# A change to a kernel

A Trainium2 kernel in raw Bass. Each change is traced through the code before it is run; then its result is given, and at the end why.

## The inputs

From the reference program:

~~~python
D_MODEL = 1024
BATCH = 1
SEQ = 512
DEPTH = 1
CHUNK = 64
MIX_WIDTH = D_MODEL
A_HEADS = 8
A_KV_HEADS = 2
A_HEAD_DIM = 64
A_WIDTH = A_HEADS * A_HEAD_DIM
WINDOW = 128
WINDOW_CHUNKS = max(1, round(WINDOW / CHUNK))
B_HEADS = 4
B_KEY_DIM = 128
B_VAL_DIM = 128
B_WIDTH = B_HEADS * B_VAL_DIM
ROPE_BASE = 10000.0
GN_EPS = 1e-5
REL_BUCKETS = 32
REL_MAX_DIST = 128
N_GROUPS = 4
EXPERTS_PER_GROUP = 4
N_EXPERTS = N_GROUPS * EXPERTS_PER_GROUP
TOP_K_IN_GROUP = 2
D_EXPERT = 512
RMS_EPS = 1e-6
IN_SPLITS = [A_WIDTH, A_KV_HEADS * A_HEAD_DIM, A_KV_HEADS * A_HEAD_DIM,
             B_HEADS * B_KEY_DIM, B_HEADS * B_KEY_DIM, B_WIDTH, B_WIDTH]
IN_COLS = sum(IN_SPLITS)
kernel_name = "hymba_swa_sink_retention_hier_moe"
_drawn_inputs = setup_inputs
def setup_inputs(seed: int = 0) -> dict:
    key = jax.random.key(seed)
    ks = jax.random.split(key, 17)
    f = jnp.float32
    nrm = lambda k, shape, s: jax.random.normal(k, shape, f) * s
    return {
        "x": nrm(ks[0], (BATCH, SEQ, D_MODEL), 1.0),
        "norm1_g": 1.0 + nrm(ks[1], (DEPTH, D_MODEL), 0.01),
        "w_in": nrm(ks[2], (DEPTH, D_MODEL, IN_COLS), D_MODEL ** -0.5),
        "attn_sinks": nrm(ks[3], (DEPTH, A_HEADS), 0.5),
        "rel_bias": nrm(ks[4], (REL_BUCKETS, A_HEADS), 0.5),
        "ret_gn_g": 1.0 + nrm(ks[5], (DEPTH, B_WIDTH), 0.01),
        "w_out": nrm(ks[6], (DEPTH, MIX_WIDTH, D_MODEL), MIX_WIDTH ** -0.5),
        "norm2_g": 1.0 + nrm(ks[7], (DEPTH, D_MODEL), 0.01),
        "router_group_w": nrm(ks[8], (DEPTH, D_MODEL, N_GROUPS), D_MODEL ** -0.5),
        "router_group_b": nrm(ks[9], (DEPTH, N_GROUPS), 0.01),
        "router_expert_w": nrm(ks[10], (DEPTH, D_MODEL, N_EXPERTS), D_MODEL ** -0.5),
        "router_expert_b": nrm(ks[11], (DEPTH, N_EXPERTS), 0.01),
        "w_gate": nrm(ks[12], (DEPTH, N_EXPERTS, D_MODEL, D_EXPERT), D_MODEL ** -0.5),
        "w_up": nrm(ks[13], (DEPTH, N_EXPERTS, D_MODEL, D_EXPERT), D_MODEL ** -0.5),
        "w_down": nrm(ks[14], (DEPTH, N_EXPERTS, D_EXPERT, D_MODEL), D_EXPERT ** -0.5),
        "final_norm_g": 1.0 + nrm(ks[15], (D_MODEL,), 0.01),
    }
def setup_inputs(seed=0):
    import zlib
    import numpy as np
    out = dict(_drawn_inputs(seed))
    spreads = {}
    factors = {'norm1_g': 3.044,
     'attn_sinks': 64.0,
     'ret_gn_g': 5.344,
     'norm2_g': 4.455,
     'router_group_b': 36.768,
     'router_expert_b': 16.765,
     'final_norm_g': 32.846}
    for name, (base, spread) in spreads.items():
        noise = np.random.default_rng([zlib.crc32(name.encode()), seed]).standard_normal(out[name].shape)
        drawn = base * np.exp(spread * noise) if base else spread * noise
        out[name] = __import__('jax').numpy.asarray(drawn.astype(out[name].dtype))
    for name, factor in factors.items():
        out[name] = (out[name] * factor).astype(out[name].dtype)
    return out
~~~

## The kernel

This version passes the check below. Parts that the changes do not touch are left out, as marked.

~~~python
from contextlib import ExitStack
import math
import numpy as np
import concourse.bass as bass
from concourse import mybir
P = 128
ALU = mybir.AluOpType
ACT = mybir.ActivationFunctionType
F32 = mybir.dt.float32
F32R = mybir.dt.float32r
I32 = mybir.dt.int32
BF16 = mybir.dt.bfloat16
AX_X = mybir.AxisListType.X
D = 1024
S = 512
T = S // P
KD = D // P
CHUNK = 64
A_HEADS, A_DIM = 8, 64
# ... lines 20 to 29 left out
WIN = 3 * CHUNK
GRAN = 2048
SEG = 512
NA, NB, NO = 3, 8, 4
N1 = NA + NB + NO
RING1, RING2, SPLIT = 4, 12, 3
PER_E = 6
# ... lines 37 to 43 stand in the diff
O_QA, O_KA, O_VA = 8192, 10240, 10752
O_QKB, O_VB, O_GB, O_MIX = 11264, 13312, 14336, 15360
O_BIAS, O_DECAY, O_ROT = 19456, 20992, 22016
O_P, O_PT = 22528, 23552
O_XG = 24576
O_SCM, O_TMP, O_COS, O_GN = 24576, 25856, 26368, 26880
O_GAIN = 26624
# ... lines 51 to 88 left out
def build(nc, x, norm1_g, w_in, attn_sinks, rel_bias, ret_gn_g, w_out, norm2_g, rg_w, rg_b, re_w, re_b,
          w_gate, w_up, w_down, final_g, table, out):
    ctx = ExitStack()
    with ctx:
# ... lines 93 to 98 left out
        def sem(name):
            return ctx.enter_context(nc.semaphore(name))
        def dram(name, shape, dt):
            return nc.dram_tensor(name, shape, dt, kind="Internal").ap()
        hi_ring, _ = sb("hi_ring", SPLIT * GRAN, F32R)
        lo_ring, _ = sb("lo_ring", SPLIT * GRAN, F32R)
        act_hi, at_hi = sb("act_hi", 4096, F32R)
        act_lo, at_lo = sb("act_lo", 4096, F32R)
        res, _ = sb("res", T * D)
# ... lines 108 to 121 left out
        y_buf = [nc.alloc_sbuf_tensor_at("y0", [P, D], F32, offset=at_hi + 2560 * 4),
                 nc.alloc_sbuf_tensor_at("y1", [P, D], F32, offset=at_lo + 2560 * 4)]
        silu_g = nc.alloc_sbuf_tensor_at("silu_g", [P, F], F32, offset=at_hi + 3584 * 4)
        hid = nc.alloc_sbuf_tensor_at("hid", [P, F], F32, offset=at_lo + 3584 * 4)
        ps = ctx.enter_context(nc.psum_tensor("ps", [P, 8, 512], F32))
        def region(o, n):
            return arena[:, o:o + n]
        ident = keep[:, C_IDENT:C_IDENT + P]
# ... lines 130 to 142 left out
        bias = region(O_BIAS, A_HEADS * WIN).rearrange("p (h j) -> p h j", h=A_HEADS)
        decay = region(O_DECAY, 1024).rearrange("p (h j) -> p h j", h=B_HEADS)
        rot = [region(O_ROT, 512), region(O_MIX + 2 * D, 512)]
# ... lines 146 to 153 left out
        prob_t = [[region(O_PT, 512), region(O_PT + 512, 512)],
                  [region(O_MIX + b * D + 512, 512) for b in range(2)]]
# ... lines 156 to 159 left out
        h_buf = [region(o, D) for o in (O_P, O_PT, O_QKB, O_QKB + D)]
        gain_rows = region(O_ROT, P)
        gain_cols = over[:, T * N_LOGITS:T * N_LOGITS + 2 * KD].bitcast(F32)
        gain1_col, gain2_col = gain_cols[:, 0:KD], gain_cols[:, KD:2 * KD]
        h2_buf = [region(O_XG, D), region(O_XG + D, D)]
        gain2 = region(O_GAIN, D)
        x2t = [region(O_P, D).rearrange("p (k s) -> p k s", k=KD),
               region(O_PT, D).rearrange("p (k s) -> p k s", k=KD)]
        x_rows = h2_buf
        sentinel = region(O_MIX, 256).bitcast(I32)
# ... lines 170 to 175 stand in the diff
        pick = [v[:, F:2 * F].rearrange("p (t s) -> p t s", t=T) for v in (act_hi, act_lo)]
        last_t = (act_hi[:, 0:F].rearrange("p (k s) -> p k s", k=KF), act_lo[:, 0:F].rearrange("p (k s) -> p k s", k=KF))
        last_y = [(act_hi[:, o:o + D], act_lo[:, o:o + D]) for o in (D, 2560)]
        joined = [region(10 * GRAN + i * D, D) for i in range(2)]
        res_t = res[:, :].rearrange("p (t d) -> p t d", t=T)
        ht_hi = act_hi[:, :].rearrange("p (k s) -> p k s", k=KD)
        ht_lo = act_lo[:, :].rearrange("p (k s) -> p k s", k=KD)
        xt = [(act_hi[:, b * D:(b + 1) * D].rearrange("p (k s) -> p k s", k=KD),
               act_lo[:, b * D:(b + 1) * D].rearrange("p (k s) -> p k s", k=KD)) for b in range(2)]
        hid_t = (act_hi[:, 2 * D:2 * D + F].rearrange("p (k s) -> p k s", k=KF),
                 act_lo[:, 2 * D:2 * D + F].rearrange("p (k s) -> p k s", k=KF))
# ... lines 187 to 190 left out
        sum_sq, rms, eps = stat[:, 0:12], stat[:, 12:24], stat[:, 44:46]
# ... lines 192 to 204 left out
        h2_dram = dram("h2_dram", (S, D), F32)
        y_dram = dram("y_dram", (2 * S, D), F32)
        meta_dram = dram("meta_dram", (S * E, 4), I32)
        x_v = x.rearrange("b (t p) d -> t p (b d)", p=P)
        out_v = out.rearrange("b (t p) d -> t p (b d)", p=P)
        w_in_v = w_in.rearrange("a (k p) n -> p (a k) n", p=P)
        w_out_v = w_out.rearrange("a (k p) n -> p (a k) n", p=P)
        w_out_heads = w_out.rearrange("a (k p) n -> p (a k) n", p=A_DIM)
        w_gate_v = w_gate.rearrange("a e (k p) n -> (a e) p k n", p=P)
        w_up_v = w_up.rearrange("a e (k p) n -> (a e) p k n", p=P)
        w_down_v = w_down.rearrange("a e (k p) n -> (a e) p k n", p=P)
# ... lines 216 to 221 stand in the diff
        w1_in = [sem(f"w1_in{s}") for s in range(RING1)]
        first_in = [sem(f"first_in{k}") for k in range(4)]
        w2_in = [sem(f"w2_in{s}") for s in range(RING2)]
        hi_done, lo_done, mm_done = sem("hi_done"), sem("lo_done"), sem("mm_done")
        sq_done, root_done, h_ready, h_turned, h_hi, h_lo = (sem(n) for n in ("sq_done", "root_done", "h_ready", "h_turned", "h_hi", "h_lo"))
        qkv_copied, v_turned, va_copied = sem("qkv_copied"), sem("v_turned"), sem("va_copied")
        dve_step, act_step = sem("dve_step"), sem("act_step")
# ... lines 229 to 246 left out
        sent_set, sent_out, meta_set, meta_sent = (
            sem(n) for n in ("sent_set", "sent_out", "meta_set", "meta_sent"))
        rows_in = [sem("rows_in0"), sem("rows_in1")]
        y_sent = [sem("y_sent0"), sem("y_sent1")]
        x_turned, x_hi, x_lo = sem("x_turned"), sem("x_hi"), sem("x_lo")
        silu_ready, hid_ready, hid_turned, hid_hi, hid_lo = (
            sem(n) for n in ("silu_ready", "hid_ready", "hid_turned", "hid_hi", "hid_lo"))
# ... lines 254 to 260 stand in the diff
        tokens_set, pick_ready, placed = sem("tokens_set"), sem("pick_ready"), sem("placed")
        idx_ready, x3_ready, pool_passed = sem("idx_ready"), sem("x3_ready"), sem("pool_passed")
        unit_passed = sem("unit_passed")
        over_set, ov_w, ov_info, ov_rows, ov_sent, ov_pe, ov_act, ov_dve = (
            sem(n) for n in ("over_set", "ov_w", "ov_info", "ov_rows", "ov_sent", "ov_pe", "ov_act", "ov_dve"))
        ov_xt = region(6 * GRAN, D).rearrange("p (k s) -> p k s", k=KD)
        ov_ht = region(7 * GRAN, F).rearrange("p (k s) -> p k s", k=KF)
        ov_row = region(8 * GRAN, 4).bitcast(I32)
# ... lines 269 to 289 left out
        def raw(slot):
            return arena[:, slot * GRAN:(slot + 1) * GRAN]
        def slot1(g):
            return g % RING1
        def hi(g):
            return hi_ring[:, (g % SPLIT) * GRAN:(g % SPLIT + 1) * GRAN]
        def lo(g):
            return lo_ring[:, (g % SPLIT) * GRAN:(g % SPLIT + 1) * GRAN]
        def raw_of(g):
            return raw(slot1(g)) if g < N1 else raw((g - N1) % RING2)
        def piece_views(g, piece):
            c = slice(piece * SEG, (piece + 1) * SEG)
            return raw_of(g)[:, c], hi(g)[:, c], lo(g)[:, c]
        def gains(g, piece):
            if g >= NA + NB:
                return [(slice(0, SEG), None)]
# ... lines 306 to 308 left out
            return [(slice(0, SEG), gain1_col[:, k:k + 1])]
        def as_chunks(ap, n=SEG):
# ... lines 311 to 313 left out
        def _(sp):
            def load_x(t):
                sp.dma_start(res_t[:, t, :], x_v[t]).then_inc(x_in[t], 16)
            def load1(g):
                if g >= RING1:
                    sp.wait_ge(lo_done, split_value(g - RING1))
                dst = raw(slot1(g))
                if g == 0:
                    for k in range(4):
                        sp.dma_start(as_chunks(dst)[:, k, :], w_in_v[:, k, 0:512]).then_inc(first_in[k], 16)
# ... lines 324 to 327 left out
                elif g == 2:
                    src = w_in_v[:, :, 512:768]
                    dst = as_chunks(dst, 256)
                elif g < NA + NB:
# ... lines 332 to 334 left out
                    for i in range(2):
                        sp.dma_start(as_chunks(dst)[:, :, 256 * i:256 * (i + 1)],
                                     src[:, :, c0 + 512 * i:c0 + 512 * i + 256]).then_inc(w1_in[slot1(g)], 16)
                    return
                else:
                    half, cols = (g - NA - NB) % 2, (g - NA - NB) // 2
                    if half == 0:
                        for kv in range(2):
                            sp.dma_start(as_chunks(dst)[kv * A_DIM:(kv + 1) * A_DIM, :, :],
# ... lines 344 to 348 left out
                sp.dma_start(dst, src).then_inc(w1_in[slot1(g)], 16)
            load_x(0)
            sp.dma_start(ident, table[:, C_IDENT:C_IDENT + P]).then_inc(ident_in, 16)
# ... lines 352 to 355 left out
            sp.dma_start(keep[:, P:C_KEEP], table[:, P:C_KEEP]).then_inc(keep_in, 16)
            for g in range(2, N1):
                load1(g)
            def load_expert(kind, e, half, slot):
                w = {"g": w_gate_v, "u": w_up_v}
                if kind == "d":
                    sp.dma_start(as_chunks(raw(slot), 2 * SEG), w_down_v[e][:, 2 * half:2 * half + 2, :]).then_inc(w2_in[slot], 16)
                else:
                    sp.dma_start(as_chunks(raw(slot)), w[kind][e][:, 4 * half:4 * half + 4, :]).then_inc(w2_in[slot], 16)
# ... lines 365 to 368 left out
            for n in range(RING2):
                kind, e = ("g", 0) if n < 2 else (kind_of(n), expert_shift(n))
                if n < RING1:
                    sp.wait_ge(lo_done, split_value(N1 - RING1 + (n - N1) % RING1))
                elif n == RING1:
                    sp.wait_ge(m_turned, T)
                    sp.wait_ge(m_lo, T)
                elif n == O_P // GRAN:
                    sp.wait_ge(lg_ready, 2 * T)
                if n == RING2 - 4:
                    sp.wait_ge(rows_in[0], 16)
                if n in (RING1 + 1, RING1 + 3):
                    sp.wait_ge(h2_out[(n - RING1) // 2], 16)
                load_expert(kind, e, n % 2, n)
            with sp.Fori(1, E // 2 - 1) as q:
                for s in range(RING2):
                    sp.wait_ge(lo_done, q * RING2 + (split_value(N1 + s + RING2) - 2 * RING2))
                    load_expert(kind_of(s), q * 2 + expert_shift(s), s % 2, s)
            for s in range(RING2):
                sp.wait_ge(lo_done, split_value(N1 + N2 - 2 * RING2 + s))
# ... lines 389 to 393 left out
            def load_unit(r, e, c):
                for half in range(2):
                    for i, w in enumerate((w_gate_v, w_up_v)):
                        sp.dma_start(as_chunks(raw(2 * i + half)), w[bass.ds(e, 1), :, 4 * half:4 * half + 4, :]
                                     .rearrange("e p k n -> (e p) k n")).then_inc(ov_w, 16)
                    sp.dma_start(as_chunks(raw(4 + half), 2 * SEG), w_down_v[bass.ds(e, 1), :, 2 * half:2 * half + 2, :]
                                 .rearrange("e p k n -> (e p) k n")).then_inc(ov_w, 16)
            def load_rows():
                for t in range(T):
                    for k in range(2):
# ... lines 404 to 411 stand in the diff
        def _(pool):
            for i, g in enumerate((norm1_g, norm2_g)):
                pool.dma_start(gain_rows[KD * i:KD * (i + 1), :], bass.AP(g.tensor, 0, [[P, KD], [1, P]])).then_inc(gain_rows_in, 16)
            pool.dma_start(bucket[0:REL_BUCKETS, :], table[0:REL_BUCKETS, C_BUCKET:C_END]).then_inc(rel_in, 16)
            pool.dma_start(rel_w[0:REL_BUCKETS, :], rel_bias).then_inc(rel_in, 16)
            nc.gpsimd.memset(sentinel, NO_ROW).then_inc(sent_set, 1)
# ... lines 418 to 425 left out
            pool.wait_ge(x_in[T - 1], 16)
# ... lines 427 to 434 left out
            pool.dma_start(bias, bass.AP(skew_dram.tensor, REL_ZERO - CHUNK,
# ... lines 436 to 446 left out
            pool.dma_start(gain2, bass.AP(norm2_g.tensor, 0, [[0, P], [1, D]])).then_inc(gain_in, 16)
            def index_records(i, t0, t1):
                pool.wait_ge(hot_ready, i)
                for f in range(2):
                    nc.gpsimd.tensor_tensor(records[:, :, t0:t1, :, f], pair_tiles[:, :, t0:t1, :],
                                            index_tiles[:, :, t0:t1, f:f + 1].to_broadcast([P, 2, t1 - t0, E]),
                                            ALU.mult).then_inc(index_ready, 1)
# ... lines 454 to 467 left out
            pool.dma_start(gain2, bass.AP(final_g.tensor, 0, [[0, P], [1, D]])).then_inc(gain_in, 16)
# ... lines 469 to 548 left out
            def add_slabs():
                for b in range(2):
                    pool.wait_ge(y_sent[b], 16 * (E // 2 - 1))
                for k in range(2):
                    for t in range(T):
                        if k:
                            pool.wait_ge(y_in[t], 16)
# ... lines 556 to 567 stand in the diff
                if g == 0:
                    act.wait_ge(first_in[piece], 16)
                elif piece == 0:
                    if g < N1:
                        act.wait_ge(w1_in[slot1(g)], w1_value(g))
                    else:
                        act.wait_ge(w2_in[g - N1], 16)
                    if g >= SPLIT:
                        act.wait_ge(mm_done, used_value(g - SPLIT))
                if g == 0 and piece == 0:
                    act.wait_ge(gains_set, 1)
                src, dst, _ = piece_views(g, piece)
                for cols, gain in gains(g, piece):
                    if gain is None:
                        ins = nc.scalar.activation(dst, src, ACT.Copy)
                    elif g == 2:
                        ins = nc.scalar.activation(dst[:, cols], src[:, cols], ACT.Copy, scale=gain)
                    else:
                        ins = nc.scalar.activation(dst, src, ACT.Copy, scale=gain)
# ... lines 587 to 602 stand in the diff
            def square_x(t):
                act.wait_ge(x_in[t], 16)
                root_mean_square(t, hi(2))
            def turned_hi(t, b):
                act.wait_ge(h_turned, T * b + t + 1)
# ... lines 608 to 616 stand in the diff
            square_x(2)
            square_x(3)
            split_piece(0, 3)
            turned_hi(2, 0)
            turned_hi(3, 0)
            for t in range(T):
                turned_hi(t, 1)
            for piece in range(4):
                split_piece(1, piece)
            for piece in range(4):
                split_piece(2, piece)
            def softmax_exp(u):
# ... lines 629 to 631 left out
                for hh in range(4):
                    row = prob[kv][:, hh // 2, hh % 2, w0:]
                    nc.scalar.activation(row, row, ACT.Exp, bias=neg_max[kv][:, hh:hh + 1],
                                         accum_out=p_sum[kv][:, hh:hh + 1]).then_inc(exp_done, 1)
# ... lines 636 to 644 left out
            def mix_hi(part, tiles=range(T)):
                if part == 0:
                    act.wait_ge(mm_done, tile_value(NA + NB - 2, T - 1))
                for t in tiles:
                    if part:
                        act.wait_ge(m_turned, t + 1)
                        rows = ps[:, 4 + t, :]
                    else:
                        act.wait_ge(mix_a, t + 1)
                        rows = mix[:, t, 0:512]
                    nc.scalar.activation(ht_hi[:, 4 * part:4 * part + 4, t * P:(t + 1) * P],
                                         rows.rearrange("p (k s) -> p k s", k=4), ACT.Copy).then_inc(m_hi, 1)
            def copy_x2(half, t):
                act.wait_ge(x2_turned, T * half + t + 1)
                if t >= 2:
                    act.wait_ge(lg_ready, T * half + t - 1)
                nc.scalar.copy(x2t[t % 2][:, 4 * half:4 * half + 4, :],
                               ps[:, 4 + t % 2, :].rearrange("p (k s) -> p k s", k=4)).then_inc(x2_copied, 1)
# ... lines 663 to 673 stand in the diff
                else:
                    act.wait_ge(half_done, t + 1)
                    nc.scalar.activation(rms[:, T + t:T + t + 1], total, ACT.Sqrt, bias=half_mean[:, t:t + 1],
                                         scale=1.0 / D).then_inc(root_done, 1)
            for g, t in STEPS:
                k = (g - NA) * T + t
                if g == 1:
# ... lines 681 to 713 left out
                if k in RET_VALUE_SLOTS:
                    act.wait_ge(gn_var, RET_VALUE_SLOTS.index(k) + 1)
                    nc.scalar.activation(gn_r, bn_mv[:, :, 1], ACT.Sqrt, bias=eps[:, 1:2]).then_inc(gn_root, 1)
# ... lines 717 to 731 left out
                if g < N1 - 1:
                    split_piece(g + 2, t)
            for piece in range(4):
                split_piece(N1 + 1, piece)
# ... lines 736 to 739 left out
            nc.scalar.activation(stat[:, 47:48], eps[:, 0:1], ACT.Silu)
# ... lines 741 to 749 left out
            def step(b, e, q, first=False, last_two=False):
# ... lines 751 to 770 left out
                for a in range(2):
# ... lines 772 to 775 left out
                    nc.scalar.activation(y_buf[b][:, a * 512:(a + 1) * 512], ps[:, 2 + a, :], ACT.Copy,
                                         scale=row_info[:, 4 * b + 2:4 * b + 3].bitcast(F32)).then_inc(y_scaled, 1)
# ... lines 778 to 793 left out
            for i in range(2):
# ... lines 795 to 797 left out
                for a in range(2):
# ... lines 799 to 802 left out
                    nc.scalar.activation(last_y[i][0][:, a * 512:(a + 1) * 512], ps[:, 2 + 2 * i + a, :], ACT.Copy,
                                         scale=row_info[:, 4 * i + 10:4 * i + 11].bitcast(F32)).then_inc(last_hi, 1)
            def copy_unit(r, e, c):
# ... lines 806 to 812 left out
                nc.scalar.activation(y_buf[0][:, :].rearrange("p (a n) -> p a n", a=2), ps[:, 2:4, :], ACT.Copy,
                                     scale=ov_row[:, 2:3].bitcast(F32)).then_inc(ov_act, 1)
            def roots(last_tile):
                load_root_table()
                for t in range(T if last_tile is None else T - 1):
                    act.wait_ge(x3_ready, t + 1)
                    root_mean_square(2 * T + t, raw(6))
                if last_tile is None:
                    return
                for a in range(2):
                    act.wait_ge(placed, T + a)
                    act.wait_ge(sq_done, 4 * T - 1 + a)
                    total = sum_sq[:, 3 * T - 1:3 * T] if a else half_sq[:, 0:1]
                    nc.scalar.activation(raw(6)[:, a * 512:(a + 1) * 512], last_tile[:, a, :], ACT.Square,
                                         accum_out=total).then_inc(sq_done, 1)
                    act.wait_ge(sq_done, 4 * T + a)
                    if a == 0:
                        nc.scalar.activation(half_mean[:, 0:1], total, ACT.Identity, bias=eps[:, 0:1],
                                             scale=1.0 / D).then_inc(half_done, 1)
                act.wait_ge(half_done, T + 1)
                nc.scalar.activation(rms[:, 3 * T - 1:3 * T], total, ACT.Sqrt, bias=half_mean[:, 0:1],
                                     scale=1.0 / D).then_inc(root_done, 1)
            long_lists(act, copy_unit, after=lambda: roots(None), otherwise=lambda: roots(ps[:, 4:6, :]))
        @block.vector
        def _(dve):
# ... lines 838 to 842 left out
            def split_piece(g, piece):
                dve.wait_ge(hi_done, 4 * g + piece + 1)
                src, src_hi, dst = piece_views(g, piece)
                for cols, gain in gains(g, piece):
                    if gain is None:
                        ins = nc.vector.tensor_tensor(dst, src, src_hi.bitcast(F32), ALU.subtract)
                    elif g == 2:
                        ins = nc.vector.scalar_tensor_tensor(dst[:, cols], src[:, cols], gain, src_hi[:, cols].bitcast(F32),
                                                             ALU.mult, ALU.subtract)
                    else:
                        ins = nc.vector.scalar_tensor_tensor(dst, src, gain, src_hi.bitcast(F32), ALU.mult, ALU.subtract)
                ins.then_inc(lo_done, 1)
            def inv_rms(c):
                dve.wait_ge(root_done, c + 1)
                step_done(nc.vector.reciprocal(rms[:, c:c + 1], rms[:, c:c + 1]))
            def row_lo(dst, bank, src_hi, ready, wait, done):
# ... lines 859 to 864 stand in the diff
                inv_rms(t)
                nc.vector.tensor_scalar(h_buf[t], res_t[:, t, :], rms[:, t:t + 1], None, ALU.mult).then_inc(h_ready, 1)
# ... lines 867 to 879 stand in the diff
            norm1(2)
            dve.wait_ge(rel_mm, 1)
            nc.vector.tensor_copy(rel_tab[0:A_HEADS, :], ps[0:A_HEADS, 6, 0:REL_LEN]).then_inc(rel_copied, 1)
            norm1(3)
            split_piece(0, 3)
            turned_lo(2, 0)
            turned_lo(3, 0)
            for t in range(T):
                turned_lo(t, 1)
            for g in range(1, 3):
                for piece in range(4):
                    split_piece(g, piece)
# ... lines 892 to 894 left out
            def window_mask():
                dve.wait_ge(bias_in, 16)
                step_done(nc.vector.memset(bias[0:CHUNK, :, 2 * CHUNK:], -1e30))
                step_done(nc.vector.memset(bias[CHUNK:P, :, 0:CHUNK], -1e30))
            def softmax_logits(u):
# ... lines 900 to 905 left out
                for half in range(2):
                    sc = ps[:, 4 + half, 0:2 * WIN].rearrange("p (h j) -> p h j", h=2)
                    ins = nc.vector.scalar_tensor_tensor(
                        prob[kv][:, :, half, CHUNK + j0:], sc[:, :, j0:], A_DIM ** -0.5,
                        bias_pairs[:, half, 2 * kv:2 * kv + 2, j0:], ALU.mult, ALU.add)
# ... lines 911 to 915 left out
                step_done(nc.vector.tensor_scalar(top, top, -1.0, None, ALU.mult))
                nc.vector.tensor_tensor(sink_d[kv], sinks[:, heads], top, ALU.add).then_inc(logit_ready, 1)
            def softmax_denom(u):
# ... lines 919 to 923 left out
                rows = prob[kv][:, :, :, w0:]
                nc.vector.tensor_tensor(rows, rows, r_denom[kv].rearrange("p (i a) -> p i a", a=2).unsqueeze(3)
                                        .to_broadcast([P, 2, 2, 2 * P - w0]), ALU.mult).then_inc(p_scaled, 1)
# ... lines 927 to 931 left out
            def rotate(n):
# ... lines 933 to 945 left out
                nc.vector.tensor_tensor(own.rearrange("p (h c) -> p h c", c=64), v8, cs, ALU.mult)
                step_done(nc.vector.tensor_tensor(rot_b.rearrange("p (h c) -> p h c", c=64), v8, sn, ALU.mult))
                nc.vector.tensor_tensor(ra[:, :, 0, :], ra[:, :, 0, :], rb[:, :, 1, :], ALU.subtract)
                nc.vector.tensor_tensor(ra[:, :, 1, :], ra[:, :, 1, :], rb[:, :, 0, :], ALU.add).then_inc(rot_ready, 1)
            def retention_mask(i):
# ... lines 951 to 954 left out
                for kt in range(T):
                    bank, c0 = ((4, 0), (5, 0), (6, 0), (6, 256))[kt]
                    near = min(2, T - kt) * P
                    ins = nc.vector.tensor_tensor(scm[:, SCM_OFF[kt]:SCM_OFF[kt] + near], ps[:, bank, c0:c0 + near],
                                                  decay[:, i, 0:near], ALU.mult)
                    for far in range(2, T - kt):
                        ins = nc.vector.scalar_tensor_tensor(
                            scm[:, SCM_OFF[kt] + far * P:SCM_OFF[kt] + (far + 1) * P],
                            ps[:, bank, c0 + far * P:c0 + (far + 1) * P], gamma_p ** (far - 1),
                            decay[:, i, P:2 * P], ALU.mult, ALU.mult)
                ins.then_inc(scm_ready, 1)
            def retention_out(i):
# ... lines 967 to 979 left out
                for t in range(T):
                    ins = nc.vector.tensor_scalar(dst[:, t, :], o[:, t, :], bn_mv[:, t, 0:1], gn_r[:, t:t + 1],
                                                  ALU.subtract, ALU.mult)
                step_done(ins)
                nc.vector.tensor_tensor(dst, dst, gb[:, :, (i % 2) * B_DIM:(i % 2 + 1) * B_DIM],
                                        ALU.mult).then_inc(mix_b, 1)
            def mix_lo(part, tiles=range(T)):
                for t in tiles:
                    rows = ps[:, 4 + t, :] if part else mix[:, t, 0:512]
                    dve.wait_ge(m_hi, T * part + t + 1)
                    nc.vector.tensor_tensor(ht_lo[:, 4 * part:4 * part + 4, t * P:(t + 1) * P],
                                            rows.rearrange("p (k s) -> p k s", k=4),
                                            ht_hi[:, 4 * part:4 * part + 4, t * P:(t + 1) * P].bitcast(F32),
                                            ALU.subtract).then_inc(m_lo, 1)
            def norm2(t):
                inv_rms(T + t)
                if t == 0:
                    dve.wait_ge(gain_in, 16)
                if t >= 2:
                    dve.wait_ge(h2_out[t % 2], 16)
                nc.vector.scalar_tensor_tensor(h2_buf[t % 2], res_t[:, t, :], rms[:, T + t:T + t + 1], gain2,
                                               ALU.mult, ALU.mult).then_inc(h2_ready, 1)
# ... lines 1002 to 1015 left out
            def gate(t0, t1):
# ... lines 1017 to 1019 left out
                for t in range(t0, t1):
                    ins = nc.vector.scalar_tensor_tensor(lg[:, t, :, :].rearrange("p g j -> p (g j)"),
                                                         ps[:, 6, t * N_LOGITS:(t + 1) * N_LOGITS], rms[:, T + t:T + t + 1],
                                                         rbias[:, :], ALU.mult, ALU.add)
# ... lines 1024 to 1031 left out
                for t in range(t0, t1):
                    ins = nc.vector.scalar_tensor_tensor(
                        standing[:, t, :, :], beaten[:, t, 0, :].unsqueeze(2).to_broadcast([P, N_GROUPS, PER_GROUP]), 4.0,
                        beaten[:, t, 1:, :], ALU.mult, ALU.add)
# ... lines 1036 to 1044 left out
            def find_ranks(t0, t1, ahead):
# ... lines 1046 to 1049 left out
                step_done(nc.vector.tensor_tensor(picked[:, :, cols], pair_hot[:, :, cols],
                                                  ahead.unsqueeze(1).to_broadcast([P, 2, (t1 - t0) * E]), ALU.mult))
# ... lines 1052 to 1056 left out
            for g, t in STEPS:
                k = (g - NA) * T + t
                if k == 0:
                    dve.wait_ge(rw_in, 32)
                    nc.vector.tensor_tensor(rw_v, rw_v, gain2_col.unsqueeze(2).to_broadcast([P, KD, N_LOGITS]),
                                            ALU.mult).then_inc(rw_scaled, 1)
# ... lines 1063 to 1071 left out
                    step_done(nc.vector.tensor_scalar(later, later, 0.0, -2.0 ** -100, ALU.is_gt, ALU.mult))
# ... lines 1073 to 1081 left out
                if g in VG_LAST:
                    pair = VG_LAST.index(g)
                    if pair:
                        dve.wait_ge(silu_done, pair * T + t + 1)
                        nc.vector.tensor_tensor(gb[:, t, :], gb[:, t, :], gn_g[:, 256 * pair:256 * pair + 256],
                                                ALU.mult).then_inc(g_ready, 1)
                if k == SILU_SLOT + 1:
                    dve.wait_ge(silu_done, T)
                    nc.vector.tensor_tensor(gb, gb, gn_g[:, 0:256].unsqueeze(1).to_broadcast([P, T, 256]),
                                            ALU.mult).then_inc(g_ready, T)
# ... lines 1092 to 1104 left out
                if g in (N1 - 3, N1 - 1):
                    cols = (g - N1 + 3) // 2
                    dve.wait_ge(mm_done, tile_value(g, t))
                    v = res_t[:, t, cols * 512:cols * 512 + 512]
# ... lines 1109 to 1111 left out
                if g < N1 - 1:
                    split_piece(g + 2, t)
# ... lines 1114 to 1137 left out
            step_done(nc.vector.tensor_tensor(diff_tiles, diff_tiles, lg[:, :, 1:, :], ALU.mult))
            nc.vector.tensor_reduce(ratio, top_diff.rearrange("p (t e) -> p t e", t=T), AX_X, ALU.add).then_inc(gate_d, 1)
            for piece in range(4):
                split_piece(N1 + 1, piece)
# ... lines 1142 to 1149 left out
            step_done(nc.vector.scalar_tensor_tensor(w_den, ratio, 1.0, g_sum, ALU.add, ALU.mult))
            step_done(nc.vector.reciprocal(weight_kt[:, 0, :], w_den))
            step_done(nc.vector.tensor_tensor(weight_kt[:, 1, :], weight_kt[:, 0, :], ratio, ALU.mult))
            step_done(nc.vector.tensor_copy(weight_hi, weight_flat))
            step_done(nc.vector.tensor_tensor(weight_lo, weight_flat, weight_hi.bitcast(F32), ALU.subtract))
            for f, part in ((2, weight_hi), (3, weight_lo)):
                nc.vector.tensor_tensor(records[:, :, :, :, f], pair_tiles,
                                        part.bitcast(F32).rearrange("p (k t) -> p k t", k=2).unsqueeze(3)
                                        .to_broadcast([P, 2, T, E]),
                                        ALU.mult).then_inc(weights_set, 1)
# ... lines 1160 to 1164 left out
            step_done(nc.vector.tensor_tensor(picked, pair_hot, slot_base.unsqueeze(1).to_broadcast([P, 2, T * E]),
                                              ALU.mult))
            step_done(nc.vector.tensor_reduce(place_kt, picked_kt, AX_X, ALU.add))
            step_done(nc.vector.scalar_tensor_tensor(place_kt, rank_kt, float(E), place_kt, ALU.mult, ALU.add))
# ... lines 1169 to 1186 left out
            def step(b, e, last=False):
                for c in range(PER_E):
                    split(e * PER_E + 4 + c, (4 + PER_E * b + c) % RING2)
                    if c == 1:
                        dve.wait_ge(silu_ready, e + 1)
                        dve.wait_ge(mm_done, e * PER_E + used_value(N1 + 3))
                        nc.vector.tensor_tensor(hid[:, :], silu_g[:, :], ps[:, 1, :], ALU.mult).then_inc(hid_ready, 1)
# ... lines 1194 to 1205 left out
            nc.vector.tensor_tensor(hid[:, :], silu_g[:, :], ps[:, 1, :], ALU.mult).then_inc(hid_ready, 1)
# ... lines 1207 to 1209 left out
            def last_rows_lo(i):
                if i:
                    dve.wait_ge(y_sent[1], 16 * (E // 2 - 1))
                for a in range(2):
                    cols = slice(a * 512, (a + 1) * 512)
                    dve.wait_ge(last_hi, 2 * i + a + 1)
                    nc.vector.scalar_tensor_tensor(last_y[i][1][:, cols], ps[:, 2 + 2 * i + a, :],
                                                   row_info[:, 4 * i + 10:4 * i + 11].bitcast(F32),
                                                   last_y[i][0][:, cols].bitcast(F32), ALU.mult, ALU.subtract
# ... lines 1219 to 1223 left out
                                            None, ALU.add).then_inc(tokens_set, 1)
            dve.wait_ge(tokens_set, 2 * T)
            for i in range(2):
                nc.vector.tensor_tensor(pick[i], order.unsqueeze(1).to_broadcast([P, T, P]),
                                        tokens[:, i * T:(i + 1) * T].unsqueeze(2).to_broadcast([P, T, P]),
                                        ALU.is_equal).then_inc(pick_ready, 1)
            last_rows_lo(0)
# ... lines 1231 to 1245 stand in the diff
                    ins = nc.vector.scalar_tensor_tensor(v, v, r_rms, gain2, ALU.mult, ALU.mult)
                else:
                    ins = nc.vector.scalar_tensor_tensor(v.rearrange("p (a n) -> p a n", a=2), rows, r_rms,
                                                         gain2.rearrange("p (a n) -> p a n", a=2), ALU.mult, ALU.mult)
                ins.then_inc(o_final, 1)
            def join_last():
                last_rows_lo(1)
                dve.wait_ge(last_lo, 4)
                for i in range(2):
                    y_hi, y_lo = (v.bitcast(F32) for v in last_y[i])
                    nc.vector.tensor_tensor(joined[i], y_hi, y_lo, ALU.add).then_inc(last_joined, 1)
            def finish():
                for t in range(T + 1):
                    if t < T:
                        v = res_t[:, t, :]
                        dve.wait_ge(y_in[t], 32)
# ... lines 1262 to 1270 stand in the diff
                dve.wait_ge(y_in[t], 32)
                dve.wait_ge(placed, t + 1)
                nc.vector.tensor_tensor(v, v, ps[:, PLACE_BANKS[t]:PLACE_BANKS[t] + 2, :], ALU.add).then_inc(x3_ready, 1)
            def finish_with_last():
# ... lines 1275 to 1281 stand in the diff
                norm_out(3, ps[:, 4:6, :])
            long_lists(dve, gate_unit, first=join_last, after=finish, otherwise=finish_with_last)
        @block.tensor
        def _(pe):
            def triple(dst, a_hi, a_lo, b_hi, b_lo, start, stop):
                nc.tensor.matmul(dst, a_hi, b_hi, start=start, stop=False)
                nc.tensor.matmul(dst, a_hi, b_lo, start=False, stop=False)
                return nc.tensor.matmul(dst, a_lo, b_hi, start=False, stop=stop)
            def turn(bank, blocks):
                for i, blk in enumerate(blocks):
                    ins = nc.tensor.transpose(ps[:, bank, i * P:(i + 1) * P], blk, ident)
                return ins
            def keep_clock(n, bank):
                w = hi(N1)
                for _ in range(n):
# ... lines 1297 to 1303 stand in the diff
                    pe.wait_ge(h_lo, t + 1)
                turn(4 + t, [h_buf[t][:, (4 * b + i) * P:(4 * b + i + 1) * P] for i in range(4)]).then_inc(h_turned, 1)
            def first_block(half, k):
                tok = slice(half * 2 * P, (half + 1) * 2 * P)
                w_hi, w_lo = (as_chunks(v)[:, k, :] for v in (hi(0), lo(0)))
                pe.wait_ge(lo_done, k + 1)
                for t in range(T):
                    cols = slice(t * P, (t + 1) * P)
                    ins = triple(ps[:, t, tok], w_hi[:, cols], w_lo[:, cols], ht_hi[:, k, tok], ht_lo[:, k, tok],
# ... lines 1313 to 1324 stand in the diff
            first_block(0, 0)
            pe.wait_ge(rel_in, 32)
            nc.tensor.matmul(ps[0:A_HEADS, 6, 0:REL_LEN], rel_w[0:REL_BUCKETS, :], bucket[0:REL_BUCKETS, :],
                             start=True, stop=True).then_inc(rel_mm, 1)
            first_block(0, 1)
            first_block(0, 2)
            pe.wait_ge(rel_copied, 1)
            turn_h(2, 0)
            pe.wait_ge(gains_set, 1)
            turn_h(3, 0)
            first_block(0, 3)
            turn_h(0, 1)
            turn_h(1, 1)
# ... lines 1338 to 1340 left out
            turn_h(2, 1)
            turn_h(3, 1)
            first_block(1, 2)
            first_block(1, 3)
            def scores(u):
# ... lines 1346 to 1351 left out
                for hh in range(4):
                    a, c = hh % 2, (hh // 2) * WIN
                    rows = slice(a * A_DIM, (a + 1) * A_DIM)
                    ins = nc.tensor.matmul(ps[:, 4 + a, c + j0:c + WIN], qa_t[rows, 2 * kv + hh // 2, t * P:(t + 1) * P],
                                           (ka_t if a == kv else ka_s)[rows, keys], start=True, stop=True)
# ... lines 1357 to 1372 left out
            def values(t):
# ... lines 1374 to 1377 left out
                for b in range(b0, 2):
                    for kv in range(2):
                        rows = slice(kv * A_DIM, (kv + 1) * A_DIM)
                        ins = nc.tensor.matmul(ps[rows, VALUE_BANKS[t], :], va[:, t - 1 + b, rows], prob_t[kv][b],
                                               start=(b == b0), stop=(b == 1))
                ins.then_inc(o_ready, 1)
            def turn_rot(n):
# ... lines 1385 to 1387 left out
                elif n < T + 2:
# ... lines 1389 to 1422 left out
            def turn_x2(n):
# ... lines 1424 to 1427 left out
                turn(4 + t % 2, [res_t[:, t, (4 * half + i) * P:(4 * half + i + 1) * P] for i in range(4)]
# ... lines 1429 to 1441 left out
            def tile_product(g, t):
# ... lines 1443 to 1452 left out
                elif g == 2:
# ... lines 1454 to 1458 left out
                else:
# ... lines 1460 to 1462 left out
                    elif g in (5, 9):
                        pe.wait_ge(rot_ready, (g - 5) + t + 1)
                    elif g == 7:
                        pe.wait_ge(gate_copied, t + 1)
                    elif g == N1 - 4:
                        pe.wait_ge(m_lo, t + 1)
                        pe.wait_ge(silu_done, T + t + 1)
                    elif g == N1 - 3:
                        pe.wait_ge(m_lo, T + t + 1)
                    elif g == N1 - 2:
# ... lines 1473 to 1648 left out
            def place_last():
# ... lines 1650 to 1669 left out
                for a in range(2):
                    nc.tensor.matmul(ps[:, PLACE_BANKS[T - 1] + a, :], ident, res_t[:, T - 1, a * 512:(a + 1) * 512],
# ... lines 1672 to 1684 left out
    half = B_DIM // 2
# ... lines 1686 to 1704 left out
def kernel(**inputs):
# ... lines 1706 to 1714 left out
    out = nc.dram_tensor("result", (1, S, D), F32, kind="ExternalOutput").ap()
# ... lines 1716 to 1718 left out
~~~

## The check

Each version is built for the chip and then run in the instruction-level simulator with its race detector on. The run must end, and the outputs must be finite and agree with the reference within bounds. A version can fail by a data race, a semaphore race, a deadlock, NaN or inf, wrong values, a read of memory that it has not written, or a refusal by the build. The simulator fills memory that was never written with NaN and refuses most reads of bytes that still belong to an earlier tile.

## Change 1, to the kernel above

~~~diff
--- before.py
+++ after.py
@@ -37,7 +37,7 @@
 N2 = PER_E * E
 UNITS = (S // P - 1) * E
 QUARTER = P // 4
-START_FILL = (4, 0, 3)
+START_FILL = (10, 2, 3)
 NO_ROW = 4096
 C_IDENT, C_ORDER, C_SLOT, C_DESC, C_KEEP = 0, 128, 256, 320, 340
 C_UPPER, C_COS, C_DECAY, C_BUCKET, C_END = 340, 468, 980, 2004, 2324
@@ -170,6 +170,7 @@
         upper = region(O_MIX + 256, P)
         zeros = region(O_MIX + 3 * D, 512)
         tokens = stat[:, 24:24 + 2 * T]
+        warm = lo_ring[:, 2 * GRAN:2 * GRAN + SEG]
         half_sq, half_mean = stat[:, 28:28 + T], stat[:, 32:32 + T]
         index_kt = norm_tmp[:, 0:4 * T].rearrange("p (c f) -> p c f", f=2)
         lg = over[:, 0:T * N_LOGITS].bitcast(F32).rearrange("p (t g j) -> p t g j", t=T, j=PER_GROUP)
@@ -216,6 +217,7 @@
         x_in = [sem(f"x_in{t}") for t in range(T)]
         rw_in, rbias_in = sem("rw_in"), sem("rbias_in")
         rw_scaled = sem("rw_scaled")
+        warm_set, x1_squared = sem("warm_set"), sem("x1_squared")
         sinks_in, cos_in, rel_in, bias_in = sem("sinks_in"), sem("cos_in"), sem("rel_in"), sem("bias_in")
         gain_rows_in, gains_turned, gains_set = sem("gain_rows_in"), sem("gains_turned"), sem("gains_set")
         gain_in, keep_in, ident_in = sem("gain_in"), sem("keep_in"), sem("ident_in")
@@ -254,7 +256,7 @@
         info_ready, y_scaled = sem("info_ready"), sem("y_scaled")
         down_ready = sem("down_ready")
         y_in = [sem(f"y_in{t}") for t in range(T)]
-        o_first, o_final, out_sent = sem("o_first"), sem("o_final"), sem("out_sent")
+        o_final, out_sent = sem("o_final"), sem("out_sent")
         zero_set, y_zeroed, y_added, inv_done = (
             sem(n) for n in ("zero_set", "y_zeroed", "y_added", "inv_done"))
         last_hi, last_lo, last_joined = (sem(n) for n in ("last_hi", "last_lo", "last_joined"))
@@ -404,8 +406,8 @@
                         sp.dma_start(raw(t)[:, k * D:(k + 1) * D],
                                      y_dram[k * S + t * P:k * S + (t + 1) * P, :]).then_inc(y_in[t], 16)
             long_lists(sp, load_unit, after=load_rows)
-            for t in (1, 0, 2, 3):
-                sp.wait_ge(o_final if t else o_first, t or 2)
+            for t in range(T):
+                sp.wait_ge(o_final, t + 1)
                 sp.dma_start(out_v[t], res_t[:, t, :]).then_inc(out_sent, 16)
             sp.wait_ge(out_sent, 16 * T)
         @block.gpsimd
@@ -556,12 +558,6 @@
                         pool.dma_start(res_t[:, t, :], y_dram[k * S + t * P:k * S + (t + 1) * P, :],
                                        accum_op=ALU.add).then_inc(y_in[t], 16)
             long_lists(pool, traffic_unit, first=write_records, otherwise=add_slabs)
-            pool.wait_ge(inv_done, 1)
-            pool.wait_ge(gain_in, 32)
-            nc.gpsimd.tensor_scalar(res_t[:, 0, :], res_t[:, 0, :], rms[:, 2 * T:2 * T + 1], None,
-                                    ALU.mult).then_inc(o_first, 1)
-            pool.wait_ge(o_first, 1)
-            nc.gpsimd.tensor_tensor(res_t[:, 0, :], res_t[:, 0, :], gain2, ALU.mult).then_inc(o_first, 1)
         @block.scalar
         def _(act):
             def split_piece(g, piece):
@@ -587,16 +583,18 @@
                 ins.then_inc(hi_done, 1)
             def load_root_table():
                 nc.scalar.activation(stat[:, 47:48], eps[:, 0:1], ACT.Sqrt)
+            def root(c):
+                nc.scalar.activation(rms[:, c:c + 1], sum_sq[:, c:c + 1], ACT.Sqrt, bias=eps[:, 0:1],
+                                     scale=1.0 / D).then_inc(root_done, 1)
             def root_mean_square(c, junk):
-                squares = c if c < T else c + T
+                squares = (c if c < 2 else c - 1) if c < T else c + T - 1
                 if c:
                     act.wait_ge(sq_done, squares)
                 rows = res_t[:, c % T, :].rearrange("p (a b) -> p a b", a=2)
                 nc.scalar.activation(junk[:, 0:D].rearrange("p (a b) -> p a b", a=2), rows,
                                      ACT.Square, accum_out=sum_sq[:, c:c + 1]).then_inc(sq_done, 1)
                 act.wait_ge(sq_done, squares + 1)
-                nc.scalar.activation(rms[:, c:c + 1], sum_sq[:, c:c + 1], ACT.Sqrt, bias=eps[:, 0:1],
-                                     scale=1.0 / D).then_inc(root_done, 1)
+                root(c)
             act.dma_start(res_t[:, 1, :], x_v[1]).then_inc(x_in[1], 16)
             act.wait_ge(eps_set, 2)
             load_root_table()
@@ -608,9 +606,10 @@
                 nc.scalar.activation(ht_hi[:, 4 * b:4 * b + 4, t * P:(t + 1) * P],
                                      ps[:, 4 + t, :].rearrange("p (k s) -> p k s", k=4), ACT.Copy).then_inc(h_hi, 1)
             square_x(0)
-            square_x(1)
+            act.wait_ge(x1_squared, 1)
+            root(1)
+            split_piece(0, 0)
             turned_hi(0, 0)
-            split_piece(0, 0)
             turned_hi(1, 0)
             split_piece(0, 1)
             split_piece(0, 2)
@@ -663,11 +662,11 @@
             def half_square(half, t):
                 act.wait_ge(x2_ready, T * half + t + 1)
                 if T * half + t:
-                    act.wait_ge(sq_done, T + T * half + t)
+                    act.wait_ge(sq_done, T + T * half + t - 1)
                 total = sum_sq[:, T + t:T + t + 1] if half else half_sq[:, t:t + 1]
                 nc.scalar.activation(ps[:, 7, :], res_t[:, t, half * 512:half * 512 + 512], ACT.Square,
                                      accum_out=total).then_inc(sq_done, 1)
-                act.wait_ge(sq_done, T + T * half + t + 1)
+                act.wait_ge(sq_done, T + T * half + t)
                 if half == 0:
                     nc.scalar.activation(half_mean[:, t:t + 1], total, ACT.Identity, bias=eps[:, 0:1],
                                          scale=1.0 / D).then_inc(half_done, 1)
@@ -859,6 +858,7 @@
                 dve.wait_ge(ready, wait)
                 nc.vector.tensor_tensor(dst, ps[:, bank, :].rearrange("p (k s) -> p k s", k=4),
                                         src_hi.bitcast(F32), ALU.subtract).then_inc(done, 1)
+            nc.vector.memset(warm.bitcast(F32), 1.0).then_inc(warm_set, 1)
             nc.vector.memset(eps[:, 0:1], RMS_EPS).then_inc(eps_set, 1)
             nc.vector.memset(eps[:, 1:2], GN_EPS).then_inc(eps_set, 1)
             def norm1(t):
@@ -867,13 +867,17 @@
             def turned_lo(t, b):
                 row_lo(ht_lo[:, 4 * b:4 * b + 4, t * P:(t + 1) * P], 4 + t, ht_hi[:, 4 * b:4 * b + 4, t * P:(t + 1) * P],
                        h_hi, T * b + t + 1, h_lo)
-            norm1(0)
-            norm1(1)
+            dve.wait_ge(x_in[1], 16)
+            nc.vector.scalar_tensor_tensor(h_buf[1], res_t[:, 1, :], 1.0, res_t[:, 1, :], ALU.mult, ALU.mult,
+                                           accum_out=sum_sq[:, 1:2]).then_inc(x1_squared, 1)
             dve.wait_ge(gains_turned, 1)
             nc.vector.tensor_copy(gain_cols, ps[:, 7, 0:2 * KD]).then_inc(gains_set, 1)
-            turned_lo(0, 0)
+            norm1(0)
+            dve.wait_ge(x1_squared, 1)
+            norm1(1)
             dve.wait_ge(gains_set, 1)
             split_piece(0, 0)
+            turned_lo(0, 0)
             turned_lo(1, 0)
             split_piece(0, 1)
             split_piece(0, 2)
@@ -1231,15 +1235,12 @@
             def gate_unit(r, e, c):
                 dve.wait_ge(ov_act, c * 4 + 2)
                 nc.vector.tensor_tensor(hid[:, :], silu_g[:, :], ps[:, 1, :], ALU.mult).then_inc(ov_dve, 1)
-            def inverse(t):
+            def norm_out(t, rows=None):
                 dve.wait_ge(root_done, 2 * T + t + 1)
                 r_rms = rms[:, 2 * T + t:2 * T + t + 1]
                 nc.vector.reciprocal(r_rms, r_rms).then_inc(inv_done, 1)
-                return r_rms
-            def norm_out(t, rows=None):
-                r_rms = inverse(t)
                 dve.wait_ge(inv_done, t + 1)
-                if t < 2:
+                if t == 0:
                     dve.wait_ge(gain_in, 32)
                 v = res_t[:, t, :]
                 if rows is None:
@@ -1262,9 +1263,7 @@
                         nc.vector.tensor_tensor(v, v, raw(t)[:, 0:D], ALU.add).then_inc(y_added, 1)
                         dve.wait_ge(y_added, t + 1)
                         nc.vector.tensor_tensor(v, v, raw(t)[:, D:2 * D], ALU.add).then_inc(x3_ready, 1)
-                    if t == 1:
-                        inverse(0)
-                    elif t:
+                    if t:
                         norm_out(t - 1)
             def add_placed(t):
                 v = res_t[:, t, :].rearrange("p (a n) -> p a n", a=2)
@@ -1275,7 +1274,7 @@
                 last_rows_lo(1)
                 add_placed(0)
                 add_placed(1)
-                inverse(0)
+                norm_out(0)
                 add_placed(2)
                 norm_out(1)
                 norm_out(2)
@@ -1297,7 +1296,7 @@
                     nc.tensor.matmul(ps[:, bank, :], w[:, 0:P], w[:, 0:SEG], start=True, stop=True)
             def fill(n):
                 for _ in range(n):
-                    nc.tensor.matmul(ps[:, 3, 0:P], ident, ident, start=True, stop=True)
+                    nc.tensor.matmul(ps[:, 3, :], warm[:, 0:P], warm, start=True, stop=True)
             def turn_h(t, b):
                 pe.wait_ge(h_ready, t + 1)
                 if b:
@@ -1313,12 +1312,13 @@
                                  half == 0 and k == 0, False)
                     if half and k == 3:
                         ins.then_inc(mm_done, 1)
+            pe.wait_ge(warm_set, 1)
+            fill(START_FILL[0])
             pe.wait_ge(ident_in, 16)
-            fill(START_FILL[0])
-            turn_h(0, 0)
             pe.wait_ge(gain_rows_in, 32)
             nc.tensor.transpose(ps[:, 7, 0:2 * KD], gain_rows[0:2 * KD, :], ident[0:2 * KD, 0:2 * KD]).then_inc(gains_turned, 1)
             fill(START_FILL[1])
+            turn_h(0, 0)
             turn_h(1, 0)
             fill(START_FILL[2])
             pe.wait_ge(h_lo, 2)
~~~

### Trace

1. The diff, hunk by hunk.
   - `START_FILL` goes from (4, 0, 3) to (10, 2, 3).
   - New view `warm`: columns 0:512 of slot 2 of `lo_ring` (F32R).
   - New semaphores `warm_set`, `x1_squared`; `o_first` removed.
   - SP sends outputs t = 0..3, each on `o_final` t+1.
   - Pool loses its two multiplies on `res_t[:, 0, :]`, with the waits on `inv_done`, `gain_in` and `o_first`.
   - ACT: `root(c)` is split out of `root_mean_square`; `squares` changes.
   - ACT start: `square_x(1)` becomes a wait on `x1_squared` plus `root(1)`; `split_piece(0, 0)` moves ahead of `turned_hi(0, 0)`.
   - `half_square`: both waits on `sq_done` drop by one.
   - DVE: memset of `warm`; the square of x tile 1 into `h_buf[1]`, sum into `sum_sq[:, 1:2]`; the start is reordered.
   - DVE: `inverse` is folded into `norm_out`; `finish` and `finish_with_last` call `norm_out(0)`.
   - PE: `fill` uses `warm` and all 512 columns of bank 3; the gain transpose into bank 7 moves before `turn_h(0, 0)`.

2. `warm`: who writes it first? DVE runs `nc.vector.memset(warm.bitcast(F32), 1.0).then_inc(warm_set, 1)` and PE has `pe.wait_ge(warm_set, 1)` before the first fill. All 512 columns are set; `warm[:, 0:P]` and `warm` lie inside. The bytes are later rewritten by DVE `split_piece(2, 0)` (g = 2, slot 2). Is that ordered after the last fill? Before it, DVE runs `turned_lo(2, 0)`, which waits for `h_hi` 3, hence ACT's `turned_hi(2, 0)` on `h_turned` 3, hence PE's `turn_h(2, 0)`, issued after `fill(START_FILL[2])`. The Trainium skill's TensorE page states that matmuls complete in program order. The order holds. The squares' junk goes to `hi(2)`, in another tensor.

3. Bank 3: a fill now sets written bits on columns 0:512, where it was 0:128. `first_block(0, 0)` for t = 3 opens with start true on columns 0:256. By the Trainium skill's PSUM page, that clears the bits of the whole 2 KiB bank in the quadrants written, here all four since M = 128. Half 1, with start false, meets clear bits in 256:512 and overwrites. No stale ones are added.

4. The square of tile 1 on DVE. `dve.wait_ge(x_in[1], 16)` covers the read. The output goes to `h_buf[1]`, arena 23552 to 24575; `norm1(1)` writes it again after `dve.wait_ge(x1_squared, 1)`. Column 1 of `sum_sq` is read by ACT `root(1)` behind `act.wait_ge(x1_squared, 1)`, and `eps` behind the earlier wait on `eps_set` 2. The sum over 1.0·x·x is the wanted square sum if the accumulator adds; the Trainium skill does not say which operation this form's accumulator uses. Two SBUF tensor inputs are the same tile, so they start in the same quadrant.

5. Could the new opening order block? PE: `warm_set`, 10 fills, `ident_in`, `gain_rows_in` 32, the transpose gives `gains_turned` 1. DVE: square, then `gains_turned`, copy, `gains_set` 1, then `norm1(0)` on `root_done` 1. ACT: square 0, root 0, `x1_squared`, root 1 (`root_done` 2), then `split_piece(0, 0)` on `first_in[0]` and `gains_set`. PE `turn_h(0, 0)` needs `h_ready` 1 from `norm1(0)`; ACT `turned_hi(0, 0)` follows; DVE `split_piece(0, 0)` needs `hi_done` 1, already issued ahead of `turned_hi`. PE waits for `h_lo` 2, which DVE gives without needing `first_block`. No cycle forms there.

6. Output side. Removing Pool's multiplies leaves tile 0 to DVE: `norm_out(0)` waits for `root_done` 9, increments and waits for `inv_done` 1, waits for `gain_in` 32, then gives `o_final` 1. Tiles 1, 2, 3 give 2, 3, 4. SP's waits t+1 match in order. In `finish`, t = 1 calls `norm_out(0)`, t = 4 calls `norm_out(3)`. This part is consistent, provided the roots arrive.

7. `sq_done` by hand, since one ACT increment is gone. At the start, c = 0: no pre-wait, value 1, wait 1. c = 1 no longer increments `sq_done`. c = 2: `squares` = 1, value 2, wait 2. c = 3: `squares` = 2, value 3, wait 3. The total is 3, where the old code had 4.

8. `half_square` with i = T·half + t. i = 0: no pre-wait, value 4, wait T+0 = 4. i = 1: pre-wait 4, value 5, wait 5. i = 7: pre-wait 10, value 11, wait 11. Consistent. In `roots`, c = 8: `squares` = 8+4−1 = 11, then 12; c = 9: 12, then 13; c = 10: 13, then 14. With `last_tile` given, the loop is `range(... T - 1)`, so it ends with `sq_done` = 14.

9. Do the two halves of the last tile follow the shift? Those lines lie in `roots`, in no hunk: `act.wait_ge(sq_done, 4 * T - 1 + a)`, then the Square with `.then_inc(sq_done, 1)`, then `act.wait_ge(sq_done, 4 * T + a)`. At a = 0 the wait is for 15. In the old version the value there was 4 + 8 + 3 = 15, exactly that constant. Now it is 14. The next increment of `sq_done` is the Square behind this very wait, on the same in-order ACT stream. The moved square of tile 1 increments `x1_squared`, not `sq_done`. All printed increments are ACT's, and the old constants account for every one with none to spare.

10. Consequence: ACT stops at 15. `half_done` never reaches T+1, `root_done` never reaches 12, so DVE's `norm_out(3, ps[:, 4:6, :])` never passes its wait, `o_final` stays at 3 and SP waits for 4 without end.

11. Is that branch run? `roots(ps[:, 4:6, :])` is the `otherwise` of `long_lists`; the other branch, `roots(None)`, runs c = 8..11 with pre-waits 11..14 and would finish. The body of `long_lists` is left out. `UNITS = (S // P - 1) * E` points to extra units for lists beyond 128 rows. The inputs give 512·2 picks over 16 experts, 64 on average; the biases are about 0.37 and 0.17 against logits of spread near 4.5, so no expert is pushed to double its mean. The short branch is the expected one.

12. Weighing: the accumulator's operation in step 4 is a small open matter and would show only at the final comparison. The wait for 15 against 14 is certain on every schedule once the short-list branch is taken, and it comes before any output comparison. The forecast is a hang of ACT in `roots`, with DVE and SP behind it.

Verdict before the run: it deadlocks (chance of passing: 4 in 100).

### Result

The version deadlocked.

~~~text
DeadlockException: Deadlock detected!
simulate(): machine quiescent with 10 timeline(s) still parked — deadlock:
  Core 0: ACT waits for an instruction of its own.
  The program has branches, so an instruction said to be still to come may never run.
  Core 0: ACT is stuck at I-1817 (Activation, kernel.py:825): sq_done (Sem142) is 14 and must be >= 15. ACT I-1817 (Activation, kernel.py:825) would add 1, but ACT is stuck at it; 1 more instruction would add to it.
  Core 0: DVE is stuck at I-2847 (Reciprocal, kernel.py:1241): root_done (Sem143) is 11 and must be >= 12. ACT I-1825 (Activation, kernel.py:832) would add 1, but comes 5 instructions after I-1817, where ACT is stuck.
  Core 0: SP is stuck at I-363 (DMACopy, kernel.py:411): o_final (Sem228) is 3 and must be >= 4. DVE I-2849 (TensorScalarPtr, kernel.py:1249) would add 1, but comes 1 instruction after I-2847, where DVE is stuck.
  Core 0: PL is stuck at I-5047 (EventSemaphore, just after kernel.py:558): barrier_Pool_Activation_PE_DVE_SP_gather (Sem96) is 1 and must be >= 4. ACT I-5038 (Drain, just after kernel.py:832) would add 1, but comes 7 instructions af
~~~

## Trying a fix

Step 9 found this fault. ACT is stuck at the Square in `roots` with `sq_done` 14 against `act.wait_ge(sq_done, 4 * T - 1 + a)`, 15 at a = 0; DVE's `root_done` 11 and SP's `o_final` 3 follow. Both waits of that loop must drop by one, as `half_square` did.

~~~diff
--- before.py
+++ after.py
@@ -821,9 +821,9 @@
                 for a in range(2):
                     act.wait_ge(placed, T + a)
-                    act.wait_ge(sq_done, 4 * T - 1 + a)
+                    act.wait_ge(sq_done, 4 * T - 2 + a)
                     total = sum_sq[:, 3 * T - 1:3 * T] if a else half_sq[:, 0:1]
                     nc.scalar.activation(raw(6)[:, a * 512:(a + 1) * 512], last_tile[:, a, :], ACT.Square,
                                          accum_out=total).then_inc(sq_done, 1)
-                    act.wait_ge(sq_done, 4 * T + a)
+                    act.wait_ge(sq_done, 4 * T - 1 + a)
                     if a == 0:
                         nc.scalar.activation(half_mean[:, 0:1], total, ACT.Identity, bias=eps[:, 0:1],
~~~

The Squares now wait for 14 and 15 and the waits behind them for 15 and 16, the values that the ACT stream reaches, so `half_done` 5, `root_done` 12 and `o_final` 4 follow. The message shows every earlier phase already passed. What remains open is the final comparison, which the hang hid: the accumulator of the tile 1 square on DVE, and a race report at the reordered end. Chance of passing: 87 in 100.

The patched version passed the check.

The run confirms that 14 and 15 before the Squares, and 15 and 16 after them, are reachable, and that the outputs then agree; the patched version was not run on a chip. The patch cures the fault: each wait still covers the increments of `sq_done` that it did before, less the one of the tile 1 square, which now counts on `x1_squared`, with no order added and no part of the change given up. The branch `roots(None)` needs no mending, but this run does not show it taken.

## Why change 1 failed

The deciding rule is that a wait can pass only if the count it asks for comes from increments that do not stand behind that same wait. It follows from the code's arithmetic, and the message confirms it. Before the change, ACT's own square of x tile 1 supplied the missing unit, so the written-out constants in `roots` were exact. A chip would hang too (not run): the Trainium skill's hang page names unsatisfiable semaphore waits as a cause.

The trace in hindsight. The forecast was right, and by the real cause. Step 9 decided it; steps 7, 8 and 10 hold on a recount and agree with the message. Step 11 estimated list lengths while the body of `long_lists` was left out; the message settles it, since ACT stood at the Square of the short-list branch. Step 4's doubt about what `accum_out` sums was not settled by the deadlock; the patched version keeps that instruction and passed, so in the simulator its values stay within the bounds. The opening order of step 5 did run through, as ACT reached the last-tile loop in `roots`.

To carry over. When a change moves one increment of a cumulative semaphore to another semaphore, recount every later wait on the old one to the end of the kernel, including waits with their own written-out constants in helpers outside the diff.
